# A change to a kernel

A Trainium2 kernel in raw Bass. Each change is traced through the code before it is run; then its result is given, and at the end why.

## The inputs

From the reference program:

~~~python
D_MODEL = 1024
BATCH = 1
SEQ = 128
DEPTH = 2
DEC_BATCH = 1
DEC_SEQ = 128
PAST_LEN = 128
GRID_W = 64
HEAD_DIM = 64
A_HEADS = 6
A_KV_HEADS = 2
A_GROUP = A_HEADS // A_KV_HEADS
WINDOW = 128
B_HEADS = 4
B_DK = 64
B_DV = 64
CHUNK = 64
F_BIAS = 3.0
C_HEADS = 6
C_Q_RANK = 256
C_KV_RANK = 128
C_NOPE = 64
C_ROPE = 32
C_QK = C_NOPE + C_ROPE
C_V = 64
A_Q = A_HEADS * HEAD_DIM
A_KV = A_KV_HEADS * HEAD_DIM
B_QK = B_HEADS * B_DK
B_V = B_HEADS * B_DV
C_OUT = C_HEADS * C_V
D_MIX = A_Q + B_V + C_OUT
IN_SIZES = (A_Q, A_KV, A_KV, B_QK, B_QK, B_V, B_V, 4 * B_HEADS, C_Q_RANK, C_KV_RANK, C_ROPE)
IN_SPLITS = tuple(sum(IN_SIZES[:i + 1]) for i in range(len(IN_SIZES) - 1))
D_IN = sum(IN_SIZES)
D_FF = 2816
N_EXPERTS = 8
TOP_K = 2
D_FF_EXPERT = 3584
N_DENSE = (DEPTH + 1) // 2
N_MOE = DEPTH // 2
Q_BLOCK = 128
ROPE_THETA = 10000.0
EPS = 1e-6
NEG_INF = -1e30
kernel_name = 'hybrid_diffusion_swa_mlstm_mla_step'
~~~

The reference program's inputs, by name, type and shape:

~~~text
x_prompt: float32 [1, 128, 1024]
x_sample: float32 [1, 128, 1024]
c: float32 [1, 1024]
cache_swa_k: float32 [1, 2, 128, 2, 64]
cache_swa_v: float32 [1, 2, 128, 2, 64]
cache_mla_ckv: float32 [1, 2, 128, 128]
cache_mla_krope: float32 [1, 2, 128, 32]
state_mlstm_C: float32 [1, 2, 2, 4, 64, 64]
state_mlstm_n: float32 [1, 2, 2, 4, 64]
state_mlstm_m: float32 [1, 2, 2, 4]
c_ctx: float32 [1024]
ada_w: float32 [2, 1024, 6144]
ada_b: float32 [2, 6144]
norm1_g: float32 [2, 1024]
norm2_g: float32 [2, 1024]
w_in: float32 [2, 1024, 2096]
a_qn_g: float32 [2, 64]
a_kn_g: float32 [2, 64]
a_sink: float32 [2, 6]
b_gate_b: float32 [2, 16]
b_hn_g: float32 [2, 64]
c_qa_g: float32 [2, 256]
c_kva_g: float32 [2, 128]
c_wuq: float32 [2, 256, 576]
c_wukv: float32 [2, 128, 768]
c_qn_g: float32 [2, 96]
c_kn_g: float32 [2, 96]
w_out: float32 [2, 1024, 1024]
ffn_w1: float32 [1, 1024, 2816]
ffn_w3: float32 [1, 1024, 2816]
ffn_w2: float32 [1, 2816, 1024]
moe_router: float32 [1, 1024, 8]
moe_w1: float32 [1, 8, 1024, 3584]
moe_w3: float32 [1, 8, 1024, 3584]
moe_w2: float32 [1, 8, 3584, 1024]
~~~

## The kernel

This version passes the check below. Parts that the changes do not touch are left out, as marked.

~~~python
import concourse.bass as bass
from concourse import mybir
from contextlib import ExitStack
import numpy as np
D = 1024
TOK = 128
DEPTH = 2
KD = D // 128
HD = 64
A_H, A_KV, A_G = 6, 2, 3
B_H = 4
C_H, C_NOPE, C_ROPE, C_V = 6, 64, 32, 64
# ... lines 13 to 16 left out
D_FF, N_EXP, D_FFE = 2816, 8, 3584
# ... lines 18 to 22 left out
FE = 1024
N_FE = -(-D_FFE // FE)
WIDE = [min(FE, D_FFE - FE * f) for f in range(N_FE)]
PIECES = [w // 256 for w in WIDE]
SLOT, N_SLOT = 2048, 7
# ... lines 28 to 74 left out
def build_program(nc, I, O):
    f32, i32, u32, f32r = mybir.dt.float32, mybir.dt.int32, mybir.dt.uint32, mybir.dt.float32r
    ALU, ACT, AX = mybir.AluOpType, mybir.ActivationFunctionType, mybir.AxisListType
    ctx = ExitStack()
    with ctx:
        def sb(name, shape, dt=f32):
            return ctx.enter_context(nc.sbuf_tensor(name, shape, dt))
        def sem(name):
            return ctx.enter_context(nc.semaphore(name))
        ring = sb("ring", [128, N_SLOT, SLOT])
        x = sb("x", [128, 2, D])
        xr = sb("xr", [128, 2, D])
# ... lines 87 to 95 left out
        C0n0 = sb("C0n0", [128, DEPTH, 2, 2, HD + 1])
        m0row = sb("m0row", [8, 1 + DEPTH])
        gate = sb("gate", [128, 2, 2, D])
        modT = sb("modT", [128, 4, KD, 2])
        modS = sb("modS", [128, 2, KD, 2])
        cT32 = sb("cT32", [128, KD, 32])
        ngT = sb("ngT", [128, 4 * KD])
        router = sb("router", [128, KD, N_EXP])
        SCR = 6912
        arena = sb("arena", [128, 2 * D_IN + 2 * SCR])
        h = arena[:, 0:2 * D_IN].rearrange("p (s c) -> p s c", s=2)
# ... lines 107 to 113 stand in the diff
        ka_out = sb("ka_out", [128, 128])
        ckv_out = sb("ckv_out", [128, 128])
        c_lat = sb("c_lat", [128, 640])
        n_pass = sb("n_pass", [128, 1], i32)
        PS = ctx.enter_context(nc.psum_tensor("PS", [128, 8, 512], f32))
        def K(name, rows=128):
            return cst[0:rows, CONST[name][0]:CONST[name][1]]
# ... lines 121 to 126 left out
        def bank(b, n=512, parts=128, a=0):
            return PS[0:parts, b, a:a + n]
        def banks(b, n, parts=128):
            return PS[0:parts, :, :].rearrange("p b n -> p (b n)")[:, b * 512:b * 512 + n]
        ident = K("ident")
        def to_all(column):
            return column.broadcast_to([column.shape[0], 128])
        ones = to_all(K("s_le_t")[:, 127:128])
        SQ, QK, QKT, VC = 0, 1728, 3456, 5760
        V1, KW, KS, CSQ = QKT + 640, QKT + 900, QKT + 1412, QKT + 900
        ST = VC + 384
        xn_flat = xnT[:, :, :, :].rearrange("p s k t -> p (s k t)")
# ... lines 139 to 147 stand in the diff
            return xr[:, s, 520:776]
        def h8_(s):
            return xn_flat[:, 1024 * s:1024 * s + 768]
# ... lines 151 to 168 left out
        xe_hi = parts[:, 6 * SLOT:6 * SLOT + 1024].rearrange("p (k t) -> p k t", k=KD)
        xe_lo = parts[:, 6 * SLOT + 1024:7 * SLOT].rearrange("p (k t) -> p k t", k=KD)
        t_hi = parts[:, 7 * SLOT:7 * SLOT + FE]
        t_lo = parts[:, 7 * SLOT + FE:8 * SLOT]
        cols = {}
        at = 0
# ... lines 175 to 181 stand in the diff
        assert at <= 288
        MFB = sb("MFB", [8, 3, 128])
        def c_(s, name, n=None):
            a, w = cols[name]
            return SM(s, a, n or w)
# ... lines 187 to 189 left out
        def add(words, src, **dims):
            n = len(loads)
            dst = slot(n, words).rearrange("p (a c) -> p a c", **dims)
            loads.append((dst, [(dst, src)]))
            return n
        def add_up(f, half):
            n = len(loads)
            dst = slot(n).rearrange("p (a c) -> p a c", a=4)
# ... lines 198 to 290 left out
        expert_at = {key: j for j, key in enumerate(expert_order)}
        assert len(expert_order) == PER_EXPERT and PER_EXPERT % N_SLOT == 0
        FULL_PER_EXPERT = 16 * PER_EXPERT // N_SLOT
        slot_full = [sem(f"slot_full{i}") for i in range(N_SLOT)]
        slot_used = sem("slot_used")
        hi_ready = sem("hi_ready")
        split_done = sem("split_done")
        first_in, x_in = sem("first_in"), sem("x_in")
        small_in = [sem(f"small_in{l}") for l in range(DEPTH)]
        adab_in = [sem(f"adab_in{i}") for i in range(2)]
# ... lines 301 to 306 stand in the diff
                 "ssq_ready", "xr_ready", "xr_T", "xnT_a", "xnT_d", "x_done",
                 "h_ready",
                 "qkA_ready", "TA", "TA_ready", "SA", "nmA", "PA", "PTA", "PTA_a", "PTA_d", "OA", "oA",
                 "cn_ready", "TC", "TC_ready", "C_mm", "C_heads", "C_headsx", "C_sq", "qkC_ready", "TC1", "TC1_a",
                 "TC1_d", "TC2", "TC2_a", "SC", "nmC", "PC", "PTC", "PTC_a", "PTC_d", "OC", "oC",
                 "absf_ready", "log_ready", "lf_ready", "bc_T", "u_ready", "qkB_T", "uT_S", "run_ready", "M_mm",
                 "Earg_ready", "E_ready", "last_mm", "WT_ready", "ws_arg", "ws_ready", "kw_ready", "num_mm",
# ... lines 314 to 321 stand in the diff
        block = ctx.enter_context(nc.Block())
        @block.sync
        def _(sp):
            for n, (_, pieces) in enumerate(loads):
# ... lines 326 to 330 left out
                for dst, src in pieces:
                    sp.dma_start(dst, src).then_inc(slot_full[n % N_SLOT], 16)
            def expert_loads(e, it):
                for j, (kind, f, i) in enumerate(expert_order):
# ... lines 335 to 342 left out
                    dst = slot(n).rearrange("p (a c) -> p a c", a=src.shape[1])
                    if j < N_SLOT:
                        sp.wait_ge(slot_used, n - N_SLOT + 1)
                    sp.wait_ge(split_done, it * PER_EXPERT + (N_SPLIT + j - N_SLOT + 1))
                    sp.dma_start(dst, src).then_inc(slot_full[n % N_SLOT], 16)
            expert_loads(0, 0)
            sp.wait_ge(Q["pass_ready"], 1)
            passes = sp.value_load(n_pass[0:1, 0:1], min_val=1, max_val=2)
# ... lines 351 to 359 left out
        def _(pool):
            pool.wait_ge(slot_full[2], 16)
            for l in range(DEPTH):
                def load(dst, src, **how):
                    pool.dma_start(dst, src, **how).then_inc(small_in[l], 16)
# ... lines 365 to 374 left out
                for par in range(2):
                    for d in range(2):
                        dst = C0n0[64 * par:64 * par + 64, l, d, :, :]
# ... lines 378 to 383 left out
            for l in range(DEPTH):
                u = 2 * l
                def store(dst, src, s=out_sem[l], **how):
                    pool.dma_start(dst, src, **how).then_inc(s, 16)
# ... lines 388 to 394 left out
                store(O["new_mlstm_C"][0, l].rearrange("d h k v -> k (d h) v"), st[:, :, 0:HD], state_out[l])
                store(O["new_mlstm_n"][0, l].rearrange("d h (k o) -> k (d h) o", o=1), st[:, :, HD:HD + 1], state_out[l],
                      allow_slow_non_contiguous=True)
# ... lines 398 to 403 stand in the diff
        @block.tensor
        def _(pe):
            mm, tr = nc.tensor.matmul, nc.tensor.transpose
# ... lines 407 to 419 left out
            def T(out, src):
                k = src.shape[0]
                return tr(out, src, ident[0:k, 0:k])
            pe.wait_ge(first_in, 16 * N_FIRST)
            T(bank(0, 2 * KD), crow[:, :])
            T(bank(1, 4 * KD), ngrow[:, :]).then_inc(setup_T, 1)
# ... lines 426 to 490 left out
            def scores_softmax_out(l, s, X, qT, kT, v, n_kt):
# ... lines 492 to 498 left out
                last.then_inc(Q["S" + X], 1)
                yield
                wait("P" + X, u + 1)
# ... lines 502 to 504 left out
                last.then_inc(Q["PT" + X], 1)
                yield
                wait("PT" + X + "_a", u + 1)
                wait("PT" + X + "_d", u + 1)
# ... lines 509 to 514 left out
                last.then_inc(Q["O" + X], 1)
# ... lines 516 to 692 left out
            def dense_ffn():
                def up(f, half, s):
                    hi, lo = split_weights(first["up", f, half])
                    if half == 0 and f >= 2:
                        wait("hT_ready", 2 * (f - 2) + s + 1)
                    for k in range(4):
                        t = slice(128 * s, 128 * s + 128)
                        last = mm3(bank(2 * (f % 2) + s), a_hi[:, 4 * half + k, t], a_lo[:, 4 * half + k, t],
                                   hi[:, k, :], lo[:, k, :], half == 0 and k == 0, half == 1 and k == 3)
                    if s == 1:
                        last.then_inc(slot_used, 1)
                    elif half == 1:
                        last.then_inc(Q["up_mm"], 1)
                def turn(f):
                    for s in range(2):
                        wait("hid_ready", 2 * f + s + 1)
                        for c in range(2):
                            last = T(bank(2 * (f % 2) + s, 128, a=128 * c), hid[s][:, 128 * c:128 * c + 128])
                        last.then_inc(Q["hid_T"], 1)
                def down(f):
                    hi, lo = split_weights(first["w2", f])
                    for s in range(2):
                        wait("hT_ready", 2 * f + s + 1)
                        for n in range(2):
                            for c in range(2):
                                a = 256 * (f % 2) + 128 * c
                                cols = slice(512 * n, 512 * n + 512)
                                last = mm3(bank(4 + 2 * s + n), ft_hi[:, s, a:a + 128], ft_lo[:, s, a:a + 128],
                                           hi[:, c, cols], lo[:, c, cols], f == 0 and c == 0, f == N_FF - 1 and c == 1)
                        if s == 0 and f == N_FF - 1:
                            last.then_inc(Q["down_mm"], 1)
                    last.then_inc(slot_used, 1)
# ... lines 725 to 740 left out
            def routing():
# ... lines 742 to 751 left out
                sel = [c_(0, "sel"), c_(1, "sel")]
                mm(bank(3, 8), K("s_lt_t"), sel[0], start=True, stop=True)
                mm(bank(3, 8, a=8), K("s_lt_t"), sel[1], start=True, stop=False)
                mm(bank(3, 8, a=8), ones, sel[0], start=False, stop=True)
                mm(bank(3, 8, a=16), ones, sel[0], start=True, stop=False)
                mm(bank(3, 8, a=16), ones, sel[1], start=False, stop=True).then_inc(Q["pos_mm"], 1)
            def experts():
                def gather():
                    for half in range(2):
                        for k in range(4):
                            for s in range(2):
                                a = 512 * half + 128 * k
# ... lines 764 to 773 stand in the diff
                gather()
                wait("pass_ready", 1)
                passes = pe.value_load(n_pass[0:1, 0:1], min_val=1, max_val=2)
                with pe.Fori(0, passes) as p:
                    with pe.Fori(0, N_EXP) as e:
                        it = p * N_EXP + e
                        def wait_it(name, per, v):
                            pe.wait_ge(Q[name], it * per + v)
                        def expert_weights(key, a):
                            j = expert_at[key]
                            pe.wait_ge(split_done, it * PER_EXPERT + (N_SPLIT + j + 1))
                            return [w.rearrange("p (a c) -> p a c", a=a) for w in (w_hi(j), w_lo(j, 3))]
                        def up(kind, f):
                            b = 2 * (kind == "w3")
                            if f:
                                wait_it("e_hid" if kind == "w3" else "e_silu", N_FE, f)
                            per = KD // PIECES[f]
                            for i in range(PIECES[f]):
                                if f == 0 and kind == "w1" and i in (0, PIECES[0] // 2):
                                    wait_it("xe_ready", 2, 1 + (i > 0))
                                hi, lo = expert_weights((kind, f, i), per)
                                for k in range(per):
                                    kk = per * i + k
                                    for n in range(WIDE[f] // 512):
                                        cols = slice(512 * n, 512 * n + 512)
                                        last = mm3(bank(b + n), xe_hi[:, kk, :], xe_lo[:, kk, :], hi[:, k, cols], lo[:, k, cols],
                                                   kk == 0, kk == KD - 1)
# ... lines 801 to 815 stand in the diff
                                    for c in range(2):
                                        a = 128 * (2 * i + c)
                                        cols = slice(512 * n, 512 * n + 512)
                                        last = mm3(bank(4 + n), t_hi[:, a:a + 128], t_lo[:, a:a + 128],
# ... lines 820 to 851 stand in the diff
                if l == 1:
                    norm_T(l, 0, 0)
                in0, out1 = in_proj(l, 0), out_proj(l, 1)
# ... lines 855 to 874 left out
        def _(act):
# ... lines 876 to 879 left out
            def link(ins):
                chain[0] += 1
                ins.then_inc(act_chain, 1)
                act.wait_ge(act_chain, chain[0])
            for dst, src, s in ((crow[0:KD, :], I["c_ctx"].rearrange("(k p) -> k p", p=128), first_in),
# ... lines 885 to 889 left out
                act.dma_start(dst, src).then_inc(s, 16)
# ... lines 891 to 896 left out
            def c_parts():
                act.wait_ge(setup_T, 1)
                act.wait_ge(zeros_ready, 3)
                A(cT32[:, :, 0:2], bank(0, 2 * KD).rearrange("p (s k) -> p k s", s=2), ACT.Silu).then_inc(c_ready, 1)
            def split_hi(n):
                act.wait_ge(slot_full[n % N_SLOT], full_at[n])
                act.wait_ge(slot_used, hi_after[n] + 1)
                A(hi_part[n], slot(n), ACT.Copy).then_inc(hi_ready, 1)
# ... lines 905 to 929 left out
            def norm(l, j, s):
                nu = 4 * l + 2 * j + s
                if nu >= 2:
                    wait("x_done", nu - 1)
                elif nu == 0:
                    act.wait_ge(x_in, 32)
                A(xr[:, s, :], x[:, s, :], ACT.Square, accum_out=c_(s, "ssq")).then_inc(Q["ssq_ready"], 1)
            def norm_out(l, j, s):
# ... lines 938 to 944 left out
                if nu in (2, 3):
# ... lines 946 to 949 left out
                    A(a_hi[:, 0:4, 128 * s:128 * s + 128], xnT[:, s, 0:4, :], ACT.Copy).then_inc(Q["xs_hi"], 1)
            def in_proj(l, s):
                for n in range(5):
# ... lines 953 to 955 left out
                    A(h[:, s, c0:c1], bank(2 + 4 * s + n % 2, c1 - c0), ACT.Copy).then_inc(Q["h_ready"], 1)
                    yield
            def softmax(l, s, X, scale, n_kt):
                u = 2 * l + s
                wait("nm" + X, u + 1)
# ... lines 961 to 967 left out
                last.then_inc(Q["P" + X], 1)
                yield
                wait("PT" + X, u + 1)
                n = 512 * n_kt
                A(R(s, QK, n), banks(4 * s, n), ACT.Copy).then_inc(Q["PT" + X + "_a"], 1)
                yield
                yield
            def group_A(l, s):
# ... lines 976 to 978 left out
                A(R(s, QKT, n), banks(4 * s, n), ACT.Copy).then_inc(Q["TA_ready"], 1)
# ... lines 980 to 986 left out
            def group_B(l, s):
                u = 2 * l + s
                wait("bc_T", u + 1)
                A(R(s, QKT, 512), bank(4 * s + 1), ACT.Copy).then_inc(Q["qkB_T"], 1)
# ... lines 991 to 1003 left out
                if s == 0:
# ... lines 1005 to 1007 left out
                    A(st[:, 260:520], bank(0, 260, 64), ACT.Copy).then_inc(Q["state_copied"], 1)
                yield
            def group_C(l, s):
# ... lines 1011 to 1013 left out
                A(R(s, QKT, 384 + 128 * s), bank(b0 + 3, 384 + 128 * s), ACT.Copy).then_inc(Q["TC_ready"], 1)
# ... lines 1015 to 1023 left out
                def kv(set_):
                    src = halves(b0 + 2, 384).rearrange("p a (h d) -> p a h d", h=3)
                    dst = heads[:, 6 + 6 * set_:12 + 6 * set_, 0:C_NOPE].rearrange("p (a h) d -> p a h d", a=2)
                    A(dst, src[:, :, :, 0:C_NOPE], ACT.Copy)
                    dst = R(s, VC + 384 * set_, 384).rearrange("p (a h d) -> p a h d", a=2, h=3)
# ... lines 1029 to 1043 left out
                A(R(s, QKT, 1024, 96), banks(b0, 1024, 96), ACT.Copy).then_inc(Q["TC1_a"], 1)
                yield
                if s == 1:
                    wait("TC2", l + 1)
                    A(R(s, QKT + 2048, 256, 96), bank(b0, 256, 96), ACT.Copy).then_inc(Q["TC2_a"], 1)
                yield from softmax(l, s, "C", C_QK ** -0.5, 1 + s)
            def out_proj(l, s):
                wait("o_T", 2 * l + s + 1)
                A(R(s, QKT, 512), bank(4 * s), ACT.Copy).then_inc(Q["oT_a"], 1)
# ... lines 1053 to 1062 left out
                    elif token == "g1":
                        gates_B(l, 1)
            def dense_start():
# ... lines 1066 to 1072 stand in the diff
                        else:
                            summed(act, first["up", f, 1])
                        A(hid[s][:, 0:FF], bank(2 * (f % 2) + s, FF), ACT.Silu).then_inc(Q["silu_ready"], 1)
                    if f + 1 < N_FF:
                        split_hi(first["up", f + 1, 1])
                    split_hi(first["w2", f])
                    for s in range(2):
                        wait("hid_T", 2 * f + s + 1)
                        if f >= 2:
                            summed(act, first["w2", f - 2])
# ... lines 1083 to 1086 left out
            def routing():
                wait("gap_ready", 1)
                a = cols["e2"][0]
                A(small[:, :, a:a + 1], small[:, :, a:a + 1], ACT.Exp).then_inc(Q["gap_exp"], 1)
                for s in range(2):
                    wait("xn_T", s + 1)
                    A(xr[:, s, 0:512], bank(4 * s), ACT.Copy).then_inc(Q["xn_a"], 1)
            def experts():
                act.wait_ge(Q["pass_ready"], 1)
                passes = act.value_load(n_pass[0:1, 0:1], min_val=1, max_val=2)
                act.wait_ge(out_sem[1], 16 * 4)
                act.wait_ge(Q["zeroed"], 1)
                with act.Fori(0, passes) as p:
                    with act.Fori(0, N_EXP) as e:
                        it = p * N_EXP + e
                        def wait_it(name, per, v):
                            act.wait_ge(Q[name], it * per + v)
                        def hi(kind, f, half):
                            j = expert_at[kind, f, half]
                            n = W0 + j
                            act.wait_ge(slot_full[n % N_SLOT], it * FULL_PER_EXPERT + (filled[n % N_SLOT] + 16 * (j // N_SLOT + 1)))
                            act.wait_ge(slot_used, it * PER_EXPERT + (n - N_HI + 1))
                            A(w_hi(j), slot(n), ACT.Copy).then_inc(hi_ready, 1)
                        def turned(f):
                            wait_it("e_T", N_FE, f + 1)
                            if f:
                                summed(act, W0 + expert_at["w2", f - 1, PIECES[f - 1] - 1], it)
                            A(t_hi[:, 0:WIDE[f]], banks(6, WIDE[f]), ACT.Copy).then_inc(Q["e_hT_hi"], 1)
                        def silu(f):
                            summed(act, W0 + expert_at["w1", f, PIECES[f] - 1], it)
                            if f:
                                wait_it("e_T", N_FE, f)
                            A(hid_e[:, 0:WIDE[f]], banks(0, WIDE[f]), ACT.Silu).then_inc(Q["e_silu"], 1)
                        for j, (kind, f, i) in enumerate(expert_order):
                            hi(kind, f, i)
                            if j == 0:
                                for half in range(2):
                                    wait_it("gather_mm", 2, half + 1)
                                    A(xe_hi[:, 4 * half:4 * half + 4, :].rearrange("p k t -> p (k t)"), bank(2 + half), ACT.Copy)\
# ... lines 1126 to 1131 stand in the diff
                                    turned(f - 1)
                            if f < N_FE - 1 and kind == "w3" and i == 3:
# ... lines 1134 to 1146 stand in the diff
                if l == 1:
                    norm(l, 0, 0)
                    norm(l, 0, 1)
# ... lines 1150 to 1173 left out
        def _(dve):
            v = nc.vector
            TT, TS, STT, RED = v.tensor_tensor, v.tensor_scalar, v.scalar_tensor_tensor, v.tensor_reduce
# ... lines 1177 to 1179 left out
            def link(ins):
                chain[0] += 1
                ins.then_inc(dve_chain, 1)
                dve.wait_ge(dve_chain, chain[0])
            def rsqrt(s, n):
                def col(name):
                    a = cols[name][0]
                    return small[:, :, a:a + n] if s is None else c_(s, name, n)
                y, t, w, bits = col("rs"), col("tmp"), col("var"), col("bits").bitcast(i32)
                link(v.tensor_single_scalar(bits, w.bitcast(i32), 1, op=ALU.logical_shift_right))
                link(TS(y.bitcast(i32), bits, -1.0, float(0x5F3759DF), ALU.mult, ALU.add))
                for _ in range(3):
                    link(TT(t, y, y, ALU.mult))
                    link(STT(t, t, -0.5, w, ALU.mult, ALU.mult))
                    link(STT(y, t, 1.5, y, ALU.add, ALU.mult))
                return y
            v.memset(m0row[:, 0:1], 0.0).then_inc(zeros_ready, 1)
# ... lines 1197 to 1202 stand in the diff
                dve.wait_ge(ng_ready, 1)
            def split_lo(n):
                dve.wait_ge(hi_ready, split_at[n] + 1)
                dve.wait_ge(slot_used, lo_after[n] + 1)
                TT(lo_part[n], slot(n), hi_part[n].bitcast(f32), ALU.subtract).then_inc(split_done, 1)
# ... lines 1208 to 1213 left out
            def columns_out(g):
# ... lines 1215 to 1220 left out
                if n in (3, 9):
# ... lines 1222 to 1224 left out
                    STT(modS[:, j, :, :], modT[:, c, :, :], 1.0, gains_l, ALU.add, ALU.mult).then_inc(Q["mod_ready"], 1)
# ... lines 1226 to 1241 left out
            def norm(l, j, s):
# ... lines 1243 to 1246 left out
                TS(xr[:, s, :], x[:, s, :], r, None, ALU.mult).then_inc(Q["xr_ready"], 1)
            def norm_out(l, j, s):
# ... lines 1249 to 1255 left out
                if nu in (2, 3):
# ... lines 1257 to 1261 left out
                    TT(a_lo[:, :, t], xnT[:, s, :, :], a_hi[:, :, t].bitcast(f32), ALU.subtract).then_inc(Q["xs_ready"], 1)
# ... lines 1263 to 1272 left out
            def softmax(l, s, X, scale, n_kt):
                u = 2 * l + s
                w = 128 * n_kt
                wait("S" + X, u + 1)
# ... lines 1277 to 1279 left out
                if X == "A":
# ... lines 1281 to 1283 left out
                    TS(c_(s, "nm"), c_(s, "mx"), -1.0, None, ALU.mult).then_inc(Q["nm" + X], 1)
                else:
                    TS(c_(s, "nm"), c_(s, "mx"), -scale, None, ALU.mult).then_inc(Q["nm" + X], 1)
                yield
                wait("P" + X, u + 1)
# ... lines 1289 to 1291 left out
                wait("PT" + X, u + 1)
                n, all_ = 512 * n_kt, 768 * n_kt
                v.tensor_copy(R(s, QK + n, all_ - n), banks(4 * s, all_)[:, n:all_]).then_inc(Q["PT" + X + "_d"], 1)
                yield
                wait("O" + X, u + 1)
                a = 0 if X == "A" else 640
                TT(o[:, s, a:a + 384].rearrange("p (h d) -> p h d", d=HD), bank(4 * s + 3, 384).rearrange("p (h d) -> p h d", d=HD),
                   c_(s, "rinv").unsqueeze(2).broadcast_to([128, 6, HD]), ALU.mult).then_inc(Q["o" + X], 1)
# ... lines 1300 to 1330 left out
            def two(s, name):
                return c_(s, name).rearrange("p (d h) -> p d h", d=2)
            def gates_B(l, s):
                wait("h_ready", 10 * l + 5 * s + 4)
                link(TT(c_(s, "g16"), h[:, s, BG:BG + 16], G(l, "b_gate_b"), ALU.add))
                STT(two(s, "absf"), gates_of(s, 1), -1.0, gates_of(s, 1), ALU.mult, ALU.max).then_inc(Q["absf_ready"], 1)
# ... lines 1337 to 1340 left out
            def log_gates_B(l, s):
                wait("log_ready", 2 * l + s + 1)
                STT(two(s, "lf"), gates_of(s, 1), 0.0, two(s, "expl"), ALU.min, ALU.subtract).then_inc(Q["lf_ready"], 1)
            def group_B(l, s):
# ... lines 1345 to 1348 left out
                TT(two(s, "u"), gates_of(s, 0), bank(4 * s, 8).rearrange("p (d h) -> p d h", d=2), ALU.subtract).then_inc(Q["u_ready"], 1)
# ... lines 1350 to 1447 left out
            def group_C(l, s):
# ... lines 1449 to 1471 left out
                v.tensor_copy(R(s, QKT + 1024, n - 1024, 96), banks(4 * s, n, 96)[:, 1024:n]).then_inc(Q["TC1_d"], 1)
                yield
                yield from softmax(l, s, "C", C_QK ** -0.5, 1 + s)
            def residual(l, j, s, n, src, tmp):
                xs = x[:, s, 512 * n:512 * n + 512]
                link(TT(tmp, src, gate[:, s, j, 512 * n:512 * n + 512], ALU.mult))
                last = TT(xs, xs, tmp, ALU.add)
                if n == 1:
                    last.then_inc(Q["x_done"], 1)
                    wait("x_done", 4 * l + 2 * j + s + 1)
                else:
                    link(last)
# ... lines 1484 to 1509 left out
            def dense_ffn():
# ... lines 1511 to 1525 left out
                for s in range(2):
                    if s == 0:
                        wait("down_mm", 1)
                    else:
                        summed(dve, first["w2", N_FF - 1])
                    for n in range(2):
                        if s == 0 and n == 0:
                            wait("spread_out", 12)
                        residual(0, 1, s, n, bank(4 + 2 * s + n), hid[0])
            def routing():
# ... lines 1536 to 1543 stand in the diff
                link(last)
                for s in range(2):
                    last = v.max(c_(s, "v8"), c_(s, "lg"))
                link(last)
                for s in range(2):
                    last = v.max_index(c_(s, "i8").bitcast(u32), c_(s, "v8"), c_(s, "lg"))
                v8 = two("v8", 2)
                TT(two("e2", 1), v8[:, :, 1:2], v8[:, :, 0:1], ALU.subtract).then_inc(Q["gap_ready"], 1)
                wait("gap_ready", 1)
                link(v.tensor_copy(two("if", 2), two("i8", 2).bitcast(u32)))
                iota8 = K("iota8").unsqueeze(1).broadcast_to([128, 2, N_EXP])
                i1, i2 = two("if", 1), two("if", 2)[:, :, 1:2]
                TT(two("eq", 8), iota8, i2.broadcast_to([128, 2, N_EXP]), ALU.is_equal)
                link(TT(two("sel", 8), iota8, i1.broadcast_to([128, 2, N_EXP]), ALU.is_equal))
                wait("gap_exp", 1)
# ... lines 1559 to 1596 stand in the diff
                wait("pass_ready", 1)
                passes = dve.value_load(n_pass[0:1, 0:1], min_val=1, max_val=2)
                with dve.Fori(0, passes) as p:
                    with dve.Fori(0, N_EXP) as e:
                        it = p * N_EXP + e
                        def wait_it(name, per, n):
                            dve.wait_ge(Q[name], it * per + n)
                        def lo(kind, f, half):
                            j = expert_at[kind, f, half]
                            dve.wait_ge(hi_ready, it * PER_EXPERT + (N_SPLIT + j + 1))
                            dve.wait_ge(slot_used, it * PER_EXPERT + (W0 + j - 3 + 1))
                            TT(w_lo(j, 3), slot(W0 + j), w_hi(j).bitcast(f32), ALU.subtract).then_inc(split_done, 1)
                        def turned(f):
                            wait_it("e_hT_hi", N_FE, f + 1)
                            TT(t_lo[:, 0:WIDE[f]], banks(6, WIDE[f]), t_hi[:, 0:WIDE[f]].bitcast(f32), ALU.subtract)\
                                .then_inc(Q["e_hT"], 1)
                        def gated(f):
                            wait_it("e_silu", N_FE, f + 1)
                            summed(dve, W0 + expert_at["w3", f, PIECES[f] - 1], it)
                            TT(hid_e[:, 0:WIDE[f]], hid_e[:, 0:WIDE[f]], banks(2, WIDE[f]), ALU.mult).then_inc(Q["e_hid"], 1)
                        for j, (kind, f, i) in enumerate(expert_order):
                            lo(kind, f, i)
                            if j == 0:
                                for half in range(2):
                                    wait_it("xe_hi", 2, half + 1)
                                    k = slice(4 * half, 4 * half + 4)
                                    TT(xe_lo[:, k, :].rearrange("p k t -> p (k t)"), bank(2 + half),
                                       xe_hi[:, k, :].rearrange("p k t -> p (k t)").bitcast(f32), ALU.subtract)\
# ... lines 1625 to 1638 stand in the diff
                            if kind == "w2" and f == N_FE - 2 and i == 0:
# ... lines 1640 to 1656 stand in the diff
                if l == 1:
                    norm(l, 0, 0)
                norm_out(l, 0, 0)
                if l == 1:
# ... lines 1661 to 1668 left out
                dve.wait_ge(state_out[l], 16 * 3)
                out1 = out_proj(l, 1)
                next(out1)
# ... lines 1672 to 1679 stand in the diff
                    split_lo(first["up", 0, 0])
                    split_lo(first["up", 0, 1])
                norm(l, 1, 1)
# ... lines 1683 to 1709 left out
~~~

## The check

Each version is built for the chip and then run in the instruction-level simulator with its race detector on. The run must end, and the outputs must be finite and agree with the reference within bounds. A version can fail by a data race, a semaphore race, a deadlock, NaN or inf, wrong values, a read of memory that it has not written, or a refusal by the build. The simulator fills memory that was never written with NaN and refuses most reads of bytes that still belong to an earlier tile. The race detector takes semaphore waits and drains, with what follows from them, as order. Queue order serves between TensorE's matmuls and transposes, except in the row-tile case below; on another engine it does not order a compute instruction's write after an earlier compute instruction's read, whatever the distance. It also counts as data races, when nothing orders them, two engines on one PSUM bank and 32-partition quadrant, reads included; two matmuls from different row tiles of one tiling mode into one bank and quadrant; and two Pool instructions in which different Q7 cores both read or both write the same 16 partitions, the cores being counted from each operand's start partition. A wait on an engine's compute instruction covers its earlier compute instructions. Most reads of SBUF or PSUM bytes last written under another tensor's name are refused, padding included.

## Change 1, to the kernel above

~~~diff
--- before.py
+++ after.py
@@ -107,7 +107,7 @@
         scr = arena[:, 2 * D_IN:2 * D_IN + 2 * SCR].rearrange("p (s c) -> p s c", s=2)
         N_HI, N_PARTS = 3, 8 * SLOT
         parts = nc.alloc_sbuf_tensor_at("parts", [128, 2 * D_IN + 2 * SCR], f32r, offset=nc.lookup_mloc(arena).addr)
-        places = arena[:, N_PARTS:N_PARTS + 6 * TOK].rearrange("p (a s t) -> p a s t", a=3, s=2)
+        P = arena[:, N_PARTS:N_PARTS + 2 * TOK].rearrange("p (s t) -> p s t", s=2)
         bias = sb("bias", [128, 2, 512])
         modrow = sb("modrow", [128, 2, 512])
         small = sb("small", [128, 2, 288])
@@ -139,9 +139,11 @@
         hid_e = xn_flat[:, 0:FE]
         hid = [xn_flat[:, 0:512], xn_flat[:, 512:1024]]
         y_e = xn_flat[:, 1024:2048]
-        acc = o[:, :, :].rearrange("p s (n c) -> p (s n) c", c=512)
-        SCAT_BANKS = (6, 7, 6, 7)
-        P, PG, PGT = places[:, 0], places[:, 1], places[:, 2]
+        zeros = sb("zeros", [128, 128])
+        n_done = zeros[:, 0:1]
+        row_x = sb("row_x", [128, 2, 2], i32)
+        row_y = sb("row_y", [128, 2, 2], i32)
+        XY = nc.dram_tensor("expert_rows", (2 * N_EXP + 1, 128, D), f32).ap()
         def num_(s):
             return xr[:, s, 0:520]
         def sig_(s):
@@ -175,7 +177,7 @@
         for name, w in (("var", 18), ("rs", 18), ("tmp", 18), ("bits", 18), ("mx", 6), ("nm", 6), ("ls", 6), ("es", 6),
                         ("g16", 16), ("absf", 8), ("expl", 8), ("lf", 8), ("m16", 16), ("u", 8), ("em", 8), ("a", 8),
                         ("mo", 8), ("ws", 8), ("lg", 8), ("v8", 8), ("i8", 8), ("if", 2), ("sel", 8),
-                        ("gt", 2 * N_EXP + 1), ("eq", 8), ("posm", 2 * N_EXP + 1),
+                        ("gap", 2), ("pj", 2), ("rj", 2), ("eq", 8), ("posm", 8),
                         ("ssq", 1), ("e2", 1), ("w1", 1), ("w2", 1), ("cnt", 1), ("rinv", 6)):
             cols[name] = (at, w)
             at += w
@@ -301,6 +303,8 @@
         out_sem = [sem("out_sem0"), sem("out_sem1")]
         state_out = [sem("state_out0"), sem("state_out1")]
         y_out = sem("y_out")
+        zero_put, xe_put, xe_in, y_put = sem("zero_put"), sem("xe_put"), sem("xe_in"), sem("y_put")
+        y_got = [sem("y_got0"), sem("y_got1")]
         dve_chain, act_chain = sem("dve_chain"), sem("act_chain")
         setup_T, c_ready, ng_ready, zeros_ready = sem("setup_T"), sem("c_ready"), sem("ng_ready"), sem("zeros_ready")
         names = ["modrow_ready", "spread", "mod_ready", "spread_out",
@@ -314,8 +318,8 @@
                  "state_copied", "num_read", "o_T", "oT_a", "oT_d",
                  "up_mm", "down_mm", "silu_ready", "hid_ready", "hid_T", "hT_hi", "hT_ready", "xs_hi", "xs_ready",
                  "xn_T", "xn_a", "xn_d", "logits_mm", "gap_ready", "gap_exp", "sel_ready", "pos_mm", "pass_ready",
-                 "P_ready", "gather_mm", "Pg_T", "xe_hi", "xe_ready", "Pg_a", "e_silu", "e_hid", "e_T", "e_hT_hi", "e_hT",
-                 "y_a", "y_d", "scat_mm", "zeroed", "acc_done"]
+                 "P_ready", "rows_ready", "gather_mm", "xe_hi", "xe_ready", "e_silu", "e_hid", "e_T", "e_hT_hi", "e_hT",
+                 "y_a", "y_d", "y_all", "zeroed"]
         Q = {n: sem(n) for n in names}
         def summed(eng, n, it=None):
             eng.wait_ge(slot_used, n + 1 if it is None else it * PER_EXPERT + (n + 1))
@@ -398,6 +402,33 @@
                 store(O["new_mlstm_m"][0:1, l].rearrange("a d h -> a (d h)"), c_(0, "mo")[0:1, :], state_out[l])
                 pool.wait_ge(Q["cn_ready"], u + 1)
                 store(O["new_mla_ckv"][0, l], ckv_out[:, :])
+            pool.wait_ge(Q["rows_ready"], 1)
+            pool.wait_ge(zero_put, 16 * (2 * N_EXP + 1))
+            pool.wait_ge(Q["xn_a"], 2)
+            pool.wait_ge(Q["xn_d"], 2)
+            for s in range(2):
+                for j in range(2):
+                    pool.indirect_dma_start(XY.rearrange("b p c -> (b p) c"),
+                                            bass.IndirectOffsetOnAxis(row_x[:, s, j:j + 1].bitcast(u32), 0),
+                                            xr[:, s, :], None).then_inc(xe_put, 16)
+            pool.wait_ge(xe_put, 16 * 4)
+            pool.wait_ge(Q["pass_ready"], 1)
+            passes = pool.value_load(n_pass[0:1, 0:1], min_val=1, max_val=2)
+            pool.dma_start(XY[0, :, 0:128], zeros[:, :]).then_inc(y_put, 16)
+            with pool.Fori(0, passes * N_EXP) as it:
+                pool.wait_ge(Q["gather_mm"], it * 2 + 2)
+                pool.dma_start(xr[:, 0, :], XY[bass.ds(it + 1, 1), :, :].rearrange("b p c -> p (b c)")).then_inc(xe_in, 16)
+                pool.wait_ge(Q["y_a"], it + 1)
+                pool.wait_ge(Q["y_d"], it + 1)
+                pool.dma_start(XY[bass.ds(it, 1), :, :].rearrange("b p c -> p (b c)"), y_e).then_inc(y_put, 16)
+            pool.wait_ge(Q["y_a"], passes * N_EXP + 1)
+            pool.wait_ge(Q["y_d"], passes * N_EXP + 1)
+            pool.dma_start(XY[bass.ds(passes * N_EXP, 1), :, :].rearrange("b p c -> p (b c)"), y_e).then_inc(y_put, 16)
+            pool.wait_ge(Q["y_all"], 1)
+            for s in range(2):
+                for j, dst in enumerate((o, xr)):
+                    pool.indirect_dma_start(dst[:, s, :], None, XY.rearrange("b p c -> (b p) c"),
+                                            bass.IndirectOffsetOnAxis(row_y[:, s, j:j + 1].bitcast(u32), 0)).then_inc(y_got[s], 16)
             for s, name in ((0, "y_prompt"), (1, "y_sample")):
                 pool.wait_ge(Q["x_done"], 7 + s)
                 pool.dma_start(O[name][0], x[:, s, :]).then_inc(y_out, 16)
@@ -764,10 +795,12 @@
                                 last = mm(bank(2 + half, 128, a=128 * k), xr[:, s, a:a + 128], P[:, s, :],
                                           start=(s == 0), stop=(s == 1))
                         last.then_inc(Q["gather_mm"], 1)
-                def scatter(s):
-                    for n in range(2):
-                        mm(bank(SCAT_BANKS[2 * s + n]), PGT[:, s, :], y_e[:, 512 * n:512 * n + 512], start=True, stop=True)\
-                            .then_inc(Q["scat_mm"], 1)
+                def take():
+                    for half in range(2):
+                        for k in range(4):
+                            a = 512 * half + 128 * k
+                            last = T(bank(2 + half, 128, a=128 * k), xr[:, 0, a:a + 128])
+                        last.then_inc(Q["gather_mm"], 1)
                 wait("xn_a", 2)
                 wait("xn_d", 2)
                 wait("P_ready", 1)
@@ -801,15 +834,16 @@
                                 last.then_inc(slot_used, 1)
                         def turn(f):
                             wait_it("e_hid", N_FE, f + 1)
-                            if f == 0:
-                                wait_it("acc_done", 4, 4)
-                            else:
+                            if f:
                                 wait_it("e_hT", N_FE, f)
                             for c in range(WIDE[f] // 128):
                                 last = T(bank(6 + c // 4, 128, a=128 * (c % 4)), hid_e[:, 128 * c:128 * c + 128])
                             last.then_inc(Q["e_T"], 1)
                         def down(f):
                             wait_it("e_hT", N_FE, f + 1)
+                            if f == 0:
+                                wait_it("y_a", 1, 1)
+                                wait_it("y_d", 1, 1)
                             for i in range(PIECES[f]):
                                 hi, lo = expert_weights(("w2", f, i), 2)
                                 for n in range(2):
@@ -820,32 +854,17 @@
                                                    hi[:, c, cols], lo[:, c, cols], f == 0 and i == 0 and c == 0,
                                                    f == N_FE - 1 and i == PIECES[f] - 1 and c == 1)
                                 last.then_inc(slot_used, 1)
-                        up("w1", 0)
-                        wait_it("y_a", 1, 1)
-                        wait_it("y_d", 1, 1)
-                        scatter(0)
-                        up("w3", 0)
-                        wait_it("acc_done", 4, 2)
-                        scatter(1)
-                        for f in range(1, N_FE):
+                        for f in range(N_FE):
                             up("w1", f)
-                            turn(f - 1)
-                            if f == N_FE - 1:
-                                for s in range(2):
-                                    last = T(bank(1, 128, a=128 * s), PG[:, s, :])
-                                last.then_inc(Q["Pg_T"], 1)
+                            if f:
+                                turn(f - 1)
                             up("w3", f)
-                            down(f - 1)
+                            if f:
+                                down(f - 1)
                         turn(N_FE - 1)
-                        wait_it("P_ready", 1, 2)
-                        wait_it("Pg_a", 1, 1)
-                        gather()
+                        pe.wait_ge(xe_in, it * 16 + 16)
+                        take()
                         down(N_FE - 1)
-                pe.wait_ge(Q["y_a"], passes * N_EXP + 1)
-                pe.wait_ge(Q["y_d"], passes * N_EXP + 1)
-                scatter(0)
-                pe.wait_ge(Q["acc_done"], passes * (4 * N_EXP) + 2)
-                scatter(1)
             modulation()
             ada = chunks(EARLY)
             for l in range(DEPTH):
@@ -1066,7 +1085,11 @@
                 for n in (first["up", 0, 0], first["up", 0, 1], first["up", 1, 0]):
                     split_hi(n)
             def dense_ffn():
+                act.wait_ge(zeros_ready, 4)
                 for f in range(N_FF):
+                    for b in range(3 * f, min(3 * f + 3, 2 * N_EXP + 1)):
+                        act.dma_start(XY[b].rearrange("p (a c) -> p a c", a=8),
+                                      zeros[:, :].unsqueeze(1).broadcast_to([128, 8, 128])).then_inc(zero_put, 16)
                     for s in range(2):
                         if s == 0:
                             wait("up_mm", f + 1)
@@ -1126,6 +1149,7 @@
                                         .then_inc(Q["xe_hi"], 1)
                             if j == 1:
                                 act.wait_ge(slot_used, it * PER_EXPERT + W0)
+                                act.wait_ge(y_put, it * 16 + 16)
                                 A(y_e[:, 0:512], bank(4), ACT.Copy).then_inc(Q["y_a"], 1)
                             if f < N_FE - 1 and kind == "w3" and i == 2:
                                 if f:
@@ -1134,13 +1158,15 @@
                                 silu(f)
                             if f == N_FE - 2 and kind == "w2" and i == 0:
                                 turned(f)
-                                wait_it("Pg_T", 1, 1)
-                                A(PGT.rearrange("p s t -> p (s t)"), bank(1, 256), ACT.Copy).then_inc(Q["Pg_a"], 1)
                             if f == N_FE - 2 and kind == "w2" and i == 1:
                                 silu(f + 1)
                         turned(N_FE - 1)
                 act.wait_ge(slot_used, passes * (N_EXP * PER_EXPERT) + W0)
+                act.wait_ge(y_put, passes * (16 * N_EXP) + 16)
                 A(y_e[:, 0:512], bank(4), ACT.Copy).then_inc(Q["y_a"], 1)
+                act.wait_ge(xe_in, passes * (16 * N_EXP))
+                act.wait_ge(y_put, passes * (16 * N_EXP) + 32)
+                A(n_done, ident[:, 0:1], ACT.Copy).then_inc(Q["y_all"], 1)
             modulation()
             ada = chunks(EARLY)
             for l in range(DEPTH):
@@ -1197,6 +1223,7 @@
             dve.wait_ge(zeros_ready, 1)
             v.memset(cT32[:, :, :], 0.0).then_inc(zeros_ready, 1)
             v.memset(bias[:, :, :], 0.0).then_inc(zeros_ready, 1)
+            v.memset(zeros[:, :], 0.0).then_inc(zeros_ready, 1)
             def gains():
                 dve.wait_ge(setup_T, 1)
                 v.tensor_copy(ngT[:, :], bank(1, 4 * KD)).then_inc(ng_ready, 1)
@@ -1536,8 +1563,6 @@
                 def two(name, n):
                     a = cols[name][0]
                     return small[:, :, a:a + n]
-                def each(name):
-                    return two(name, 1).broadcast_to([128, 2, N_EXP])
                 wait("logits_mm", 1)
                 for s in range(2):
                     last = v.tensor_copy(c_(s, "lg"), bank(4 * s + 2, N_EXP))
@@ -1559,38 +1584,35 @@
                 link(TS(two("w1", 1), two("e2", 1), 1.0, None, ALU.add))
                 link(v.reciprocal(two("w1", 1), two("w1", 1)))
                 link(TT(two("w2", 1), two("w1", 1), two("e2", 1), ALU.mult))
-                gt = two("gt", 8)
-                TT(gt, two("sel", 8), each("w1"), ALU.mult)
-                link(TT(two("lg", 8), two("eq", 8), each("w2"), ALU.mult))
-                TT(gt, gt, two("lg", 8), ALU.add)
                 TT(two("sel", 8), two("sel", 8), two("eq", 8), ALU.add).then_inc(Q["sel_ready"], 1)
                 for s in range(2):
                     wait("xn_T", s + 1)
                     v.tensor_copy(xr[:, s, 512:1024], bank(4 * s + 1)).then_inc(Q["xn_d"], 1)
                 wait("sel_ready", 1)
                 wait("pos_mm", 1)
+                RED(c_(0, "cnt"), bank(3, 8, a=16), AX.X, ALU.max)
+                posm = two("posm", 8)
+                link(STT(posm, bank(3, 16).rearrange("p (s e) -> p s e", s=2), 1.0, two("sel", 8), ALU.add, ALU.mult))
+                link(TS(posm, posm, -1.0, None, ALU.add))
                 for s in range(2):
-                    link(STT(c_(s, "posm", 8), bank(3, 8, a=8 * s), 1.0, c_(s, "sel"), ALU.add, ALU.mult))
-                    link(TS(c_(s, "posm", 8), c_(s, "posm", 8), -1.0, None, ALU.add))
-                    TS(c_(s, "posm")[:, 8:16], c_(s, "posm", 8), -float(TOK), None, ALU.add)
-                    v.tensor_copy(c_(s, "gt")[:, 8:16], c_(s, "gt", 8))
-                    v.memset(c_(s, "posm")[:, 16:17], -1.0)
-                    link(v.memset(c_(s, "gt")[:, 16:17], 0.0))
-                link(RED(c_(0, "cnt"), bank(3, 8, a=16), AX.X, ALU.max))
+                    last = TS(P[:, s, :], K("iota"), c_(s, "posm")[:, 0:1], None, ALU.is_equal)
+                last.then_inc(Q["P_ready"], 1)
                 link(TS(c_(0, "cnt"), c_(0, "cnt"), float(TOK), 1.0, ALU.is_gt, ALU.add))
                 v.tensor_copy(n_pass[:, :], c_(0, "cnt")).then_inc(Q["pass_ready"], 1)
             def experts():
-                def make_places(i):
-                    for s in range(2):
-                        pos = c_(s, "posm")[:, bass.ds(i, 1)]
-                        TS(P[:, s, :], K("iota"), pos, None, ALU.is_equal)
-                        last = TS(PG[:, s, :], K("iota"), pos, c_(s, "gt")[:, bass.ds(i, 1)], ALU.is_equal, ALU.mult)
-                    last.then_inc(Q["P_ready"], 1)
-                def add_scattered(it, s):
-                    for i in (2 * s, 2 * s + 1):
-                        dve.wait_ge(Q["scat_mm"], it * 4 + (i + 1))
-                        TT(acc[:, i, :], acc[:, i, :], bank(SCAT_BANKS[i]), ALU.add).then_inc(Q["acc_done"], 1)
-                make_places(0)
+                posm, pj, rj, gap = [small[:, :, cols[n][0]:cols[n][0] + cols[n][1]] for n in ("posm", "pj", "rj", "gap")]
+                one, both = [small[:, :, cols[n][0]:cols[n][0] + 8] for n in ("eq", "sel")]
+                chosen = small[:, :, cols["if"][0]:cols["if"][0] + 2]
+                link(TT(both, both, posm, ALU.mult))
+                link(TT(one, one, posm, ALU.mult))
+                RED(pj[:, :, 0], both, AX.X, ALU.add)
+                link(RED(pj[:, :, 1], one, AX.X, ALU.add))
+                link(TT(pj[:, :, 0], pj[:, :, 0], pj[:, :, 1], ALU.subtract))
+                TS(gap, pj, TOK - 0.5, float(N_EXP * TOK - TOK), ALU.is_gt, ALU.mult)
+                link(STT(rj, chosen, float(TOK), pj, ALU.mult, ALU.add))
+                link(TT(rj, rj, gap, ALU.add))
+                v.tensor_copy(row_x[:, :, :], rj)
+                TS(row_y[:, :, :], rj, float(TOK), None, ALU.add).then_inc(Q["rows_ready"], 1)
                 wait("xn_a", 2)
                 v.memset(banks(4, 1024), 0.0).then_inc(Q["zeroed"], 1)
                 wait("zeroed", 1)
@@ -1625,14 +1647,12 @@
                                         .then_inc(Q["xe_ready"], 1)
                             if j == 1:
                                 dve.wait_ge(slot_used, it * PER_EXPERT + W0)
+                                dve.wait_ge(y_put, it * 16 + 16)
                                 v.tensor_copy(y_e[:, 512:1024], bank(5)).then_inc(Q["y_d"], 1)
                             if kind == "w3" and f < N_FE - 1 and i == 2:
                                 if f:
                                     turned(f - 1)
-                                else:
-                                    add_scattered(it, 0)
                             if kind == "w1" and f == 1 and i == 2:
-                                add_scattered(it, 1)
                                 gated(0)
                             if kind == "w2" and f < N_FE - 2 and i == 2:
                                 gated(f + 1)
@@ -1640,17 +1660,17 @@
                                 turned(f)
                             if kind == "w2" and f == N_FE - 2 and i == 2:
                                 gated(f + 1)
-                                wait_it("Pg_T", 1, 1)
-                                make_places(it + 1)
                         turned(N_FE - 1)
                 dve.wait_ge(slot_used, passes * (N_EXP * PER_EXPERT) + W0)
+                dve.wait_ge(y_put, passes * (16 * N_EXP) + 16)
                 v.tensor_copy(y_e[:, 512:1024], bank(5)).then_inc(Q["y_d"], 1)
-                add_scattered(passes * N_EXP, 0)
-                add_scattered(passes * N_EXP, 1)
-                dve.wait_ge(Q["acc_done"], passes * (4 * N_EXP) + 4)
                 for s in range(2):
-                    for n in range(2):
-                        residual(1, 1, s, n, acc[:, 2 * s + n, :], hid[0])
+                    dve.wait_ge(y_got[s], 32)
+                    ys = o[:, s, :]
+                    link(TS(ys, ys, c_(s, "w1"), None, ALU.mult))
+                    link(STT(ys, xr[:, s, :], c_(s, "w2"), ys, ALU.mult, ALU.add))
+                    link(TT(ys, ys, gate[:, s, 1, :], ALU.mult))
+                    TT(x[:, s, :], x[:, s, :], ys, ALU.add).then_inc(Q["x_done"], 1)
             modulation()
             ada = chunks(EARLY)
             for l in range(DEPTH):
@@ -1672,8 +1692,7 @@
                 norm(l, 1, 0)
                 norm_out(l, 1, 0)
                 if l == 1:
-                    v.memset(acc, 0.0)
-                    v.memset(PGT, 0.0)
+                    pass
                 for _ in out1:
                     pass
                 if l == 0:
~~~

### Trace

**Step 1. Hunks in order.**
- `places` (three planes) becomes `P`, arena columns 16384 to 16640.
- `acc`, `SCAT_BANKS`, `PG`, `PGT` go. New: `zeros` [128,128], `n_done` (its column 0), `row_x`, `row_y` (i32, [128,2,2]), DRAM `XY` (17,128,1024).
- `small`: `gt` goes, `posm` shrinks 17 to 8, `gap`, `pj`, `rj` arrive.
- Semaphores: `zero_put`, `xe_put`, `xe_in`, `y_put`, two `y_got`, `rows_ready`, `y_all` in; `Pg_T`, `Pg_a`, `scat_mm`, `acc_done` out.
- Pool: four scatters of `xr`, a loop of block loads and `y_e` stores, four gathers.
- PE: `scatter` replaced by `take()` into banks 2, 3; `turn`, `down` and the loop order change.
- ACT: 17 zeroing DMAs in `dense_ffn`, `y_put` waits, final `y_all`.
- DVE: fourth `zeros_ready` increment; `P` in routing; row arithmetic; new final combine; the `acc` and `PGT` memsets go.

**Step 2. Columns and space.** Do the columns of `small` fit? 72 (four 18s), 24, 16, 24, 16, 40, 24, 2, 8, 6 (gap, pj, rj), 8, 8, 5, 6 sum to 259, below 288. SBUF grows by 512+16+16 bytes per partition. Some allocations are in omitted lines, so the total cannot be formed. `P` starts at exactly `N_PARTS` = 8*2048, beyond the `parts` slots that the expert loop uses, and is written and read as arena. The arena has 2*2096+13824 = 18016 columns.

**Step 3. Row numbers.** `posm` = (bank+1)*sel - 1, so pos where selected and -1 elsewhere. `both` = sel*posm sums to pos1+pos2; `one` = eq*posm sums to pos2, because `eq` is the second choice. After the subtraction `pj` = (pos1, pos2). `gap` is 896 when pj > 127.5. Expert 3, pos 5: row 389, block 3. Expert 3, pos 130: 384+130+896 = 1410 = 11*128+2, block 11, the second-pass block. Expert 7, pos 255: 896+255+896 = 2047, last row of block 15; `row_y` is 2175, and `XY` has 2176 rows. All are whole numbers, exact in fp32. Rows of different tokens and choices are distinct, so neither one scatter nor two scatters in flight share a row.

**Step 4. DVE order in that arithmetic.** Is `RED(pj[:, :, 0], ...)` visible to the subtraction? It has no link, but the next RED has one, and a wait on an engine's compute instruction covers its earlier compute instructions. `TS(gap...)` is covered by the linked STT on `rj`. `row_x` is covered by `rows_ready` on `row_y`. `both` overwrites `sel`, which PE reads: DVE has passed `wait("pos_mm", 1)`. `RED(cnt)` now reads bank 3 before the `P_ready` increment, so PE's gather into bank 3, behind `P_ready`, cannot collide with it.

**Step 5. Zeroing.** `zeros` is memset fourth; ACT waits `zeros_ready` 4. The printed wait for 3 still means the first three, since all increments are DVE's in order. Blocks 3f to 3f+2 for f = 0..5 cover 0 to 16, ending at `min(...,17)`. This needs at least six dense turns; 2816 hidden columns in pieces of at most 512 give six or more. Pool waits 16*17 for all before scattering.

**Step 6. Scatter.** Source `xr[:, s, :]` is complete: `xn_a` 2 and `xn_d` 2. The offsets wait on `rows_ready`. Four DMAs share `xe_put`, but the only wait is the full 64. The Trainium skill's DMA page warns that an intermediate count says nothing; no intermediate count is used.

**Step 7. Loop, it = 0.** The small zero store brings `y_put` to 16. Pool, past its full `xe_put` wait for the scatters' reads of `xr`, waits `gather_mm` 2, met by the initial `gather()`, and loads `XY[1]` into `xr[:,0]`. ACT and DVE at j == 1 wait `y_put` 16, then copy banks 4, 5 (zeros) to `y_e`; Pool stores `XY[0]`, ordered behind the small store through `y_put`. PE's `down(0)` waits `y_a` 1 and `y_d` 1 before overwriting banks 4, 5. `take()` waits `xe_in` 16.

**Step 8. it = 7 to 8 and the last.** At 7, block 8 is loaded and block 7 receives the result of iteration 6. At 8, block 8 receives expert 7's first-pass result, matching `row_y` = row_x + 128. Could this overwrite block 8 before its load finishes? The store needs `y_a` 9, which needs `slot_used` from iteration 7's last `down`, which follows `take()` behind `xe_in` 128. Closed. With passes 2, it = 15 loads block 16, which exists; the trailing store also goes to 16, after that load. With passes 1, it = 7 loads block 8 and the trailing store goes there.

**Step 9. Two DMAs on one semaphore.** Load it+1 waits for the `take()` of it, which waited for load it. Store it waits for a `y_a` which itself waited `y_put` 16*it+16. One DMA is therefore outstanding on each. `y_put` ends at 16 + 128*passes + 16, exactly the value before `y_all`.

**Step 10. Deadlock.** Pool in iteration it needs `gather_mm` from `take()` of it-1, then `y_a` and `y_d` at j == 1. These need only earlier work and store it-1. PE in `take()` needs load it, issued before Pool blocks on `y_a`. ACT's wait for out_sem[1] concerns stores Pool issues before the new section. No cycle appears.

**Step 11. Removed waits.** `turn(0)` lost `acc_done`. Who last reads banks 6, 7? ACT and DVE, bank 6 in `turned(3)` and bank 7 in `turned(2)`; `down(3)` waited `e_hT` on PE. On the first trip the printed bank 6 reader is the logits copy, before `sel_ready` and `pos_mm`. `take()` lost `P_ready` and `Pg_a`: bank 2 was last read by `gated(3)` and bank 3 by `gated(2)`, and `turn(3)` waited `e_hid`. Bank 1 no longer holds PG transposes. `take` yields dimensions by slots, the layout that `xr`ᵀ·`P` gave.

**Step 12. Final gathers.** `xr` last served PE's `take()`, which the trailing `y_a` covers. `o` was read by PE's out-projection long before. `y_all` covers all stores and loads. `n_done` overwrites a column of `zeros`, whose DMA readers ended before `y_put` moved on. DVE waits the full 32 of each `y_got[s]`, then forms w1*o + w2*xr, times `gate[:, s, 1, :]`, plus x, with links between dependent steps. `x_done` goes to 7 and 8, as Pool expects.

**Step 13. Legality.** Indirect DMA is on Pool, with [128,1] offsets and no cast; no Pool access touches PSUM. `rearrange("b p c -> p (b c)")` has b of size 1, so each partition's run is contiguous. DVE converts fp32 to int32 on output.

**Step 14. Weighing.** No fault was found. The riskiest access is the block store over rows that were loaded one iteration earlier; `pe.wait_ge(xe_in, it * 16 + 16)` before `take()` closes it. Remaining doubt lies in how the detector sees the four scatters in flight, and in unseen space. The forecast is a pass.

Verdict before the run: it passes the check (chance of passing: 80 in 100).

### Result

The version passed the check. It also gave the right result on a Trainium2 chip.

## Why change 1 passed

A near version produced NaN or inf:

~~~text
NonfiniteError: expert_x has 31744 nan elements, 24.21875%
~~~

From that version to this one (the hunks that bear on the fault; 5 others are left out):

~~~diff
--- before.py
+++ after.py
@@ -304,5 +304,5 @@
         state_out = [sem("state_out0"), sem("state_out1")]
         y_out = sem("y_out")
-        xe_put, xe_in, y_put = sem("xe_put"), sem("xe_in"), sem("y_put")
+        zero_put, xe_put, xe_in, y_put = sem("zero_put"), sem("xe_put"), sem("xe_in"), sem("y_put")
         y_got = [sem("y_got0"), sem("y_got1")]
         dve_chain, act_chain = sem("dve_chain"), sem("act_chain")
@@ -414,20 +415,18 @@
             pool.wait_ge(Q["pass_ready"], 1)
             passes = pool.value_load(n_pass[0:1, 0:1], min_val=1, max_val=2)
+            pool.dma_start(XY[0, :, 0:128], zeros[:, :]).then_inc(y_put, 16)
             with pool.Fori(0, passes * N_EXP) as it:
                 pool.wait_ge(Q["gather_mm"], it * 2 + 2)
-                pool.dma_start(xr[:, 0, :], XE[bass.ds(it + 1, 1), :, :].rearrange("b p c -> p (b c)")).then_inc(xe_in, 16)
+                pool.dma_start(xr[:, 0, :], XY[bass.ds(it + 1, 1), :, :].rearrange("b p c -> p (b c)")).then_inc(xe_in, 16)
                 pool.wait_ge(Q["y_a"], it + 1)
                 pool.wait_ge(Q["y_d"], it + 1)
-                pool.dma_start(YE[bass.ds(it, 1), :, :].rearrange("b p c -> p (b c)"), y_e).then_inc(y_put, 16)
+                pool.dma_start(XY[bass.ds(it, 1), :, :].rearrange("b p c -> p (b c)"), y_e).then_inc(y_put, 16)
             pool.wait_ge(Q["y_a"], passes * N_EXP + 1)
             pool.wait_ge(Q["y_d"], passes * N_EXP + 1)
-            pool.dma_start(YE[bass.ds(passes * N_EXP, 1), :, :].rearrange("b p c -> p (b c)"), y_e).then_inc(y_put, 16)
-            pool.wait_ge(xe_in, passes * (16 * N_EXP))
-            pool.wait_ge(y_put, passes * (16 * N_EXP) + 32)
-            pool.memset(n_done[:, :], 1.0).then_inc(Q["y_all"], 1)
+            pool.dma_start(XY[bass.ds(passes * N_EXP, 1), :, :].rearrange("b p c -> p (b c)"), y_e).then_inc(y_put, 16)
             pool.wait_ge(Q["y_all"], 1)
             for s in range(2):
                 for j, dst in enumerate((o, xr)):
-                    pool.indirect_dma_start(dst[:, s, :], None, YE.rearrange("b p c -> (b p) c"),
+                    pool.indirect_dma_start(dst[:, s, :], None, XY.rearrange("b p c -> (b p) c"),
                                             bass.IndirectOffsetOnAxis(row_y[:, s, j:j + 1].bitcast(u32), 0)).then_inc(y_got[s], 16)
             for s, name in ((0, "y_prompt"), (1, "y_sample")):
@@ -1162,4 +1165,7 @@
                 act.wait_ge(y_put, passes * (16 * N_EXP) + 16)
                 A(y_e[:, 0:512], bank(4), ACT.Copy).then_inc(Q["y_a"], 1)
+                act.wait_ge(xe_in, passes * (16 * N_EXP))
+                act.wait_ge(y_put, passes * (16 * N_EXP) + 32)
+                A(n_done, ident[:, 0:1], ACT.Copy).then_inc(Q["y_all"], 1)
             modulation()
             ada = chunks(EARLY)
~~~

The place that could most easily have broken is the block load. Each token is scattered only to its own rows of `XY`, yet the loop loads all 128 rows of a block with `XY[bass.ds(it + 1, 1), :, :]` into `xr[:, 0, :]`. An expert with fewer than 128 tokens leaves rows unscattered.

Two places keep this right. ACT writes `zeros` over every block, 3 per turn for `f` = 0 to 4 and 2 at `f` = 5, 17 in all. Pool then holds its scatters behind `pool.wait_ge(zero_put, 16 * (2 * N_EXP + 1))`, which is 272. Every row is thus defined, and none of ACT's zeroing can land over a token. The Trainium skill's DMA page says data has landed only at the full 16 per DMA; 272 is the full count of 17 DMAs.

The near version has no `zero_put` semaphore, so it lacks these stores and their wait; its `XE`, whose declaration is not printed, must be the "expert_x" of the message, since it is the tensor that the loop loads. The message's 31744 elements are 31 rows of 1024, and 24.21875% of 131072, which is one 128 x 1024 block. So one block was read with 97 rows written. It is likely block 1, the first that the loop loads; the message gives no index. The deciding rule comes from the check: memory never written is NaN.

The trace in hindsight. The forecast was right. Step 5 comes nearest to deciding it: it counts 17 zeroed blocks and Pool's wait of 16*17 before the scatters. It does not say why they are needed, namely that a block load reads rows that no token fills. Step 14 ranks another access as riskiest, so the near version's fault was closed only in passing.

Recounted: 259 columns, row 1410, row 2047, `xe_in` 128, and a final `y_put` of 128*passes + 32.

The result settles step 14's doubts about four scatters in flight and about unseen space. Step 2 left the space total open because of omitted lines, and step 5 inferred the number of dense turns from an upper bound of 512.

To carry over. When a one-hot gather that fills unused rows with zeros is replaced by a scatter to DRAM and a full-block load, check who writes the rows that no token reaches, and that this write has fully landed before the scatter.
